# A change to a kernel

A Trainium2 kernel in raw Bass. Each change is traced through the code before it is run; then its result is given, and at the end why.

## The inputs

From the reference program:

~~~python
D_MODEL = 1024
BATCH = 1
SEQ = 1024
DEPTH = 2
DEC_BATCH = 1
DEC_SEQ = 256
PAST_LEN = 128
N_EVEN = (DEPTH + 1) // 2
N_ODD = DEPTH // 2
D_FF = 4 * D_MODEL
EPS = 1e-6
GDN_HEADS = 4
GDN_DK = 128
GDN_DV = 128
GDN_CONV = 5
GDN_CHUNK = 64
GDN_W = GDN_HEADS * GDN_DV
GDN_COLS = 4 * GDN_W + 4 * GDN_HEADS
RWKV_HEADS = 8
RWKV_N = 64
RWKV_W = RWKV_HEADS * RWKV_N
RWKV_DECAY_LORA = 64
RWKV_AAA_LORA = 64
RWKV_GATE_LORA = 128
RWKV_LN_EPS = 64e-5
RWKV_COLS = 3 * RWKV_W + 2 * RWKV_DECAY_LORA + 2 * RWKV_AAA_LORA + RWKV_GATE_LORA
P_EVEN = GDN_COLS + RWKV_COLS
MLA_HEADS = 8
MLA_Q_LORA = 256
MLA_KV_LORA = 128
MLA_NOPE = 128
MLA_ROPE = 64
MLA_V = 128
ROPE_BASE = 10000.0
Q_BLOCK = 128
P_ODD = MLA_Q_LORA + MLA_KV_LORA + MLA_ROPE
kernel_name = 'hybrid_gdn_rwkv7_mla_encoder'
~~~

The reference program's inputs, by name, type and shape:

~~~text
x_prompt: float32 [1, 1024, 1024]
x_sample: float32 [1, 256, 1024]
norm_mix_pre: float32 [2, 1024]
norm_mix_post: float32 [2, 1024]
norm_ffn_pre: float32 [2, 1024]
norm_ffn_post: float32 [2, 1024]
w_ff1: float32 [2, 1024, 4096]
w_ff2: float32 [2, 4096, 1024]
w_in_even: float32 [1, 1024, 3984]
w_out_even: float32 [1, 1024, 1024]
gdn_conv: float32 [1, 5, 1536]
gdn_A_log: float32 [1, 2, 4]
gdn_dt_bias: float32 [1, 2, 4]
gdn_o_norm: float32 [1, 128]
rwkv_mu: float32 [1, 2, 1920]
rwkv_w0: float32 [1, 2, 512]
rwkv_w2: float32 [1, 2, 64, 512]
rwkv_a0: float32 [1, 2, 512]
rwkv_a2: float32 [1, 2, 64, 512]
rwkv_g2: float32 [1, 128, 512]
rwkv_k_k: float32 [1, 512]
rwkv_k_a: float32 [1, 512]
rwkv_r_k: float32 [1, 8, 64]
rwkv_ln_g: float32 [1, 512]
rwkv_ln_b: float32 [1, 512]
w_in_odd: float32 [1, 1024, 448]
mla_q_norm: float32 [1, 256]
mla_w_q_b: float32 [1, 256, 1536]
mla_kv_norm: float32 [1, 128]
mla_w_kv_b: float32 [1, 128, 2048]
w_out_odd: float32 [1, 1024, 1024]
~~~

## The kernel

This version passes the check below. Parts that the changes do not touch are left out, as marked.

~~~python
import math
from contextlib import ExitStack
import numpy as np
import concourse.bass as bass
from concourse import mybir
F32 = mybir.dt.float32
F32R = mybir.dt.float32r
ACT = mybir.ActivationFunctionType
ALU = mybir.AluOpType
AX = mybir.AxisListType
P = 128
D = 1024
KB = D // P
T_PROMPT, T_SAMPLE = 1024, 256
NT = T_PROMPT + T_SAMPLE
TILES = NT // P
TILES_P = T_PROMPT // P
D_FF = 4 * D
EPS = 1e-6
GH, GD = 4, 128
# ... lines 21 to 32 left out
SPAN = T_PROMPT + PAD + T_SAMPLE
PIECES = ((0, 512), (512, 512), (1024, 256))
LEVELS = 7
MH, NOPE, ROPE, MV = 8, 128, 64, 128
Q_LORA, KV_LORA = 256, 128
def bc(ap, n):
    return ap.unsqueeze(2).broadcast_to([ap.shape[0], ap.shape[1], n])
def bcm(ap, m):
    return ap.unsqueeze(1).broadcast_to([ap.shape[0], m, ap.shape[1]])
class Chain:
    def __init__(self, eng, sem, i=None, per=0, before=0):
        self.eng, self.sem, self.i, self.per, self.before, self.n = eng, sem, i, per, before, 0
    def __call__(self, ins):
        self.n += 1
        ins.then_inc(self.sem, 1)
        self.eng.wait_ge(self.sem, self.n if self.i is None else self.i * self.per + (self.before + self.n))
    def done(self):
        assert self.i is None or self.n == self.per, (self.sem, self.n, self.per)
class Env:
    def __init__(self, nc, stack, tag):
        self.nc, self.stack, self.tag, self.made = nc, stack, tag, []
    def sb(self, name, shape, dtype=F32):
        return self.stack.enter_context(self.nc.sbuf_tensor(f"{self.tag}_{name}", shape, dtype))
    def pair(self, name, shape):
        return [self.sb(f"{name}_{part}", shape, F32R) for part in ("high", "low")]
    def banks(self, n):
        return [self.stack.enter_context(self.nc.psum_tensor(f"{self.tag}_bank{i}", [P, 512], F32)) for i in range(n)]
    def sem(self, name):
        sem = self.sems.enter_context(self.nc.semaphore(f"{self.tag}_{name}"))
        self.made.append(sem)
        return sem
# ... lines 64 to 67 left out
    pe.matmul(out, stationary[0], moving[1], start=False, stop=False)
    return pe.matmul(out, stationary[1], moving[0], start=False, stop=stop)
def both(pair, *index):
    return tuple(part[index] for part in pair)
def residual_norm(nc, E, x_src, x_dst, hT, ident, X, g_post, g_pre):
# ... lines 73 to 87 stand in the diff
    def of(views, t):
        return views[0][:, t, :] if t < TILES_P else views[1][:, t - TILES_P, :]
    def col(v, t):
        return v[:, t:t + 1]
    def part(t):
        return slice(None), slice(None), slice(t * P, (t + 1) * P)
    with nc.Block() as block:
        @block.sync
        def _(sp):
# ... lines 97 to 110 stand in the diff
                    if t + AHEAD < TILES:
                        load(t + AHEAD)
                    sp.dma_start(of(x_dst, t), X[:, t, :]).then_inc(stored, 16)
                sp.wait_ge(stored, 16 * TILES)
            else:
                for t in range(1, TILES):
                    if t >= AHEAD:
                        sp.wait_ge(loaded[t % AHEAD], 16 * (t // AHEAD))
                    load(t)
# ... lines 120 to 126 stand in the diff
                if mixed:
# ... lines 128 to 134 stand in the diff
                act.wait_ge(turned, t + 1)
                act.activation(hT[0][part(t)], ps[t % 2][:, :, :], ACT.Copy).then_inc(high_done, 1)
            act.wait_ge(eps_set, 1)
            for t in range(-2, TILES):
                if mixed and t + 2 < TILES:
                    mix_root_of(t + 2)
                if pre and 0 <= t + 1 < TILES:
                    x_root_of(t + 1)
                if pre and t >= 0:
# ... lines 144 to 149 stand in the diff
                    pool.wait_ge(mix_scaled, t + 1)
                    pool.tensor_tensor(X[:, t, :], X[:, t, :], x_old[t % AHEAD][:, :], ALU.add).then_inc(x_updated, 1)
        @block.vector
        def _(dve):
            def mixer(t):
                dve.wait_ge(mix_root, t + 1)
                dve.reciprocal(col(rc1, t), col(rt1, t)).then_inc(mix_inverse, 1)
                dve.wait_ge(mix_inverse, t + 1)
                dve.scalar_tensor_tensor(X[:, t, :], X[:, t, :], col(rc1, t), gpost[:, :], ALU.mult, ALU.mult).then_inc(mix_scaled, 1)
            def rows(t):
                dve.wait_ge(x_root, t + 1)
                dve.reciprocal(col(rc2, t), col(rt2, t)).then_inc(x_inverse, 1)
                dve.wait_ge(x_inverse, t + 1)
                if t >= 2:
                    dve.wait_ge(turned, t - 1)
                dve.scalar_tensor_tensor(h[t % 2][:, :], X[:, t, :], col(rc2, t), gpre[:, :], ALU.mult, ALU.mult).then_inc(h_ready, 1)
            def low(t):
# ... lines 167 to 173 stand in the diff
                if pre and 0 <= t + 1 < TILES:
                    rows(t + 1)
                if pre and t >= 0:
# ... lines 177 to 182 stand in the diff
                    if t >= 2:
                        pe.wait_ge(low_done, t - 1)
                    for k in range(KB):
                        last = pe.transpose(ps[t % 2][:, k, :], h[t % 2][:, k * P:(k + 1) * P], ident[:, :])
                    last.then_inc(turned, 1)
def in_proj_fm(nc, E, hT, w_in, first_col, turns, dst, weights, conv):
# ... lines 189 to 194 left out
    mixed = [E.sb(f"mixed{j}", [P, SPAN]) for j in range(3)]
# ... lines 196 to 200 left out
        E.sem(n) for n in ("w_high", "w_low", "multiplied", "copied", "taps_done", "silu_done", "dve_chain", "zeroed",
                           "taps_loaded", "setup_chain"))
# ... lines 203 to 206 left out
    with nc.Block() as block:
        @block.sync
        def _(sp):
# ... lines 210 to 214 left out
            def store(i, j):
                sp.wait_ge(silu_done if conv else taps_done, 3 * i + j + 1 + (0 if conv else CREDIT))
                blk = dst[bass.ds(i * 3 + j, 1)].rearrange("b p n -> p b n")
                sp.dma_start(blk[:, :, 0:T_PROMPT], mixed[j][:, 0:T_PROMPT].unsqueeze(1)).then_inc(stored[j], 16)
                sp.dma_start(blk[:, :, T_PROMPT:NT], mixed[j][:, T_PROMPT + PAD:SPAN].unsqueeze(1)).then_inc(stored[j], 16)
# ... lines 220 to 231 left out
        def _(pe):
            with pe.Fori(0, turns) as i:
                for j in range(3):
                    pe.wait_ge(w_low, 3 * i + j + 1)
                    for q, (t0, n) in enumerate(PIECES):
                        pe.wait_ge(copied, 9 * i + 3 * j + q + 1)
                        for k in range(KB):
                            last = product(pe, bank[BANK[3 * j + q]][:, 0:n], both(w[j], slice(None), k),
                                           both(hT, slice(None), k, slice(t0, t0 + n)), k == 0, k == KB - 1)
# ... lines 241 to 248 left out
        def silu(act, i, j):
            act.wait_ge(taps_done, 3 * i + j + 1 + CREDIT)
            act.activation(mixed[j][:, :], mixed[j][:, :], ACT.Silu).then_inc(silu_done, 1)
        @block.scalar
        def _(act):
            act.wait_ge(zeroed, 3)
            act.sem_inc(copied, CREDIT)
            def high(i, j):
                act.wait_ge(w_loaded[j], 16 * i + 16)
                act.activation(w[j][0][:, :, :], w_raw[j][:, :, :], ACT.Copy).then_inc(w_high, 1)
            def turn(i, more):
                for j in range(3):
                    act.wait_ge(taps_done, 3 * i + j + 1)
                    for q, (t0, n) in enumerate(PIECES):
                        act.wait_ge(multiplied, 9 * i + 3 * j + q + 1)
                        at = PAD + t0 if q < 2 else PAD + t0 + PAD
                        act.activation(padded[j][:, at:at + n], bank[BANK[3 * j + q]][:, 0:n], ACT.Copy).then_inc(copied, 1)
                    if more:
                        high(i + 1, j)
                    if conv and j > 0:
                        silu(act, i, j - 1)
                if conv:
                    silu(act, i, 2)
            for j in range(3):
                high(0, j)
            with act.Fori(0, turns - 1) as i:
                turn(i, True)
            turn(turns - 1, False)
        @block.vector
        def _(dve):
# ... lines 279 to 290 left out
            with dve.Fori(0, turns) as i:
                link = Chain(dve, dve_chain, i, 3 * (n_taps - 1))
                for j in range(3):
# ... lines 294 to 296 left out
                    out = mixed[j][:, :].unsqueeze(1)
                    for u in range(n_taps):
                        src = padded[j][:, PAD - reach + u:PAD - reach + u + SPAN].unsqueeze(1)
# ... lines 300 to 307 left out
def in_proj_tm(nc, E, hT, w_in, gates, z_dst):
# ... lines 309 to 314 left out
        E.sem(n) for n in ("w_loaded", "w_high", "w_low", "multiplied", "silu_done", "ab_done"))
    stored = [E.sem(f"stored{j}") for j in range(2)]
    with nc.Block() as block:
# ... lines 318 to 326 left out
        def _(pe):
            for t in range(TILES):
# ... lines 329 to 331 left out
                for half, (c0, n) in enumerate(((0, GW), (GW, n_ab))):
                    for k in range(KB):
                        if t + half == 0:
                            pe.wait_ge(w_low, k + 1)
                        last = product(pe, bank[2 * (t % 4) + half][:, 0:n], both(hT, slice(None), k, slice(t * P, (t + 1) * P)),
                                       both(w, slice(None), k, slice(c0, c0 + n)), k == 0, k == KB - 1)
# ... lines 338 to 357 left out
def feed_forward(nc, E, hT, acc, w1, w2):
    GB = 2
    GROUPS = D_FF // (GB * P)
    NQ = len(PIECES)
# ... lines 362 to 370 left out
        E.sem(n) for n in ("w1_loaded", "w2_loaded", "w1_high", "w1_low", "w2_high", "w2_low", "up_product", "relu_done",
                           "squared", "f_high", "f_low", "down_product", "added", "zeroed"))
# ... lines 373 to 377 left out
    with nc.Block() as block:
# ... lines 379 to 411 left out
        def _(act):
# ... lines 413 to 417 left out
            def group(i, more):
                def high(u):
                    q, b = UNITS[u]
                    t0, n = PIECES[q]
                    act.wait_ge(squared, UP * i + u + 1 + 2)
                    act.activation(f[0][:, b, t0:t0 + n], square[u % 2][:, 0:n], ACT.Copy).then_inc(f_high, 1)
# ... lines 424 to 454 left out
        def _(dve):
# ... lines 456 to 460 left out
            with dve.Fori(0, GROUPS) as i:
                def low(u):
                    q, b = UNITS[u]
                    t0, n = PIECES[q]
                    dve.wait_ge(f_high, UP * i + u + 1)
                    dve.tensor_tensor(f[1][:, b, t0:t0 + n], square[u % 2][:, 0:n], f[0][:, b, t0:t0 + n].bitcast(F32),
                                      ALU.subtract).then_inc(f_low, 1)
# ... lines 468 to 481 left out
def prepare_tokens(nc, E, ins, ident, eps, gates, rates, conv_fm, shift_fm, fm_both, fm_dir, tm_both, tm_dir):
# ... lines 483 to 486 left out
    squares = two("squares", [P, 3 * GH, P])
# ... lines 488 to 519 left out
    def blocks(ap):
# ... lines 521 to 525 left out
    with nc.Block() as block:
        @block.sync
        def _(sp):
# ... lines 529 to 534 left out
            def reload_rk(n):
                if n + 2 < TILES:
                    sp.wait_ge(s["from_k"], 4 * n + 4)
                    sp.wait_ge(s["low"], 2 * n + 2)
# ... lines 539 to 545 left out
            sp.dma_start(a_log[:, :], ins["gdn_A_log"].rearrange("n d h -> (n d h)").partition_broadcast(P)).then_inc(s["rate_params"], 16)
            sp.dma_start(dt[:, :], ins["gdn_dt_bias"].rearrange("n d h -> (n d h)").partition_broadcast(P)).then_inc(s["rate_params"], 16)
# ... lines 548 to 590 left out
        def _(pe):
            def turn(n):
                j = n % 2
                pe.wait_ge(qkv_loaded[j], 16 * (n // 2) + 16)
                pe.wait_ge(rk_loaded[j], 16 * (n // 2) + 16)
                if n == 1:
                    pe.wait_ge(s["turned_out"], 2)
                elif n >= 2:
                    pe.wait_ge(s["normal"], 3 * (n - 2) + 3)
                for k in range(GH):
                    pe.transpose(bank[V_BANK[0]][:, k * P:(k + 1) * P], qkv[j][:, 2 * GH + k, :], ident[:, :])
                for k in range(RB):
                    last = pe.transpose(bank[V_BANK[1]][:, k * P:(k + 1) * P], rk[j][:, 2 * RB + k, :], ident[:, :])
                last.then_inc(s["turned"], 1)
# ... lines 605 to 621 left out
            def gate(n):
                pe.wait_ge(s["low"], 2 * n + 2)
# ... lines 624 to 674 left out
        def _(act):
            def squares_qk(n):
# ... lines 677 to 681 left out
                act.activation(squares[j][:, 0:2 * GH, :], qkv[j][:, 0:2 * GH, :], ACT.Square).then_inc(s["squared"], 1)
                act.activation(th[j][:, :], rk[j][:, 12, :], ACT.Tanh).then_inc(s["low"], 1)
                act.wait_ge(s["from_k"], 4 * n + 1)
                act.activation(squares[j][:, 2 * GH:3 * GH, :], kk_raw[j][:, :, :], ACT.Square).then_inc(s["squared"], 1)
# ... lines 686 to 693 left out
            def sigmoids(n):
                j = n % 2
                act.activation(sg[j][:, :], rk[j][:, 14, :], ACT.Sigmoid).then_inc(s["low"], 1)
# ... lines 697 to 833 left out
def mix_scopes(nc, phase, dram, ins, acc, gates, ident, conv_fm, shift_fm, z_tm, stop):
# ... lines 835 to 838 left out
    with ExitStack() as own:
        def sb(name, shape):
            return own.enter_context(nc.sbuf_tensor(name, shape, F32))
# ... lines 842 to 849 left out
def recurrences(nc, E, ins, ident, rates, shift_fm, fm_both, fm_dir, tm_both, tm_dir, out):
    G, GR = 6, 4
# ... lines 852 to 856 left out
    AHEAD = 3
# ... lines 858 to 862 left out
    X = [Xp[quad[g]][:, slot[g], :, :] for g in range(G)]
# ... lines 864 to 943 left out
    def mixed_halves(pair, m, first, h=None):
        n, rows = 1 << m, pair[:, :, :, :]
        at, blocks = (0, GR * P // (2 * n)) if h is None else (h * P, P // (2 * n))
# ... lines 947 to 961 left out
    with nc.Block() as block:
        @block.sync
        def _(sp):
# ... lines 965 to 976 left out
            def load_dir(d, i, o):
                t = tile(d, i, o)
                sp.dma_start(td[d][:, :].unsqueeze(1), tm_dir[d][bass.ds(t, 1)].rearrange("o p n -> p o n")).then_inc(dir_in[d], 16)
# ... lines 980 to 1008 left out
        def _(pe):
# ... lines 1010 to 1054 left out
            def turn(i, n, d, src):
                if n > 0:
                    pe.wait_ge(s["turned_out"], 4 * i + n)
                for k in range(RB):
                    last = pe.transpose(ps[:, 0, k * P:(k + 1) * P], src[d][:, k, :], ident[:, :])
                last.then_inc(s["turned"], 1)
# ... lines 1061 to 1285 left out
        def _(act):
# ... lines 1287 to 1315 left out
            def turned(i, n, d, part):
                act.wait_ge(s["turned"], 4 * i + n + 1)
                act.activation(BK[d][:, part, :], ps[:, 0, :], ACT.Copy).then_inc(s["turned_out"], 1)
# ... lines 1319 to 1480 left out
        def _(dve):
# ... lines 1482 to 1575 left out
            def one_turn(i, more):
# ... lines 1577 to 1590 left out
                for d in range(2):
                    flat = S_r[d][:, :, :, :].rearrange("p k a n -> p k (a n)")
                    scaled = dve.tensor_tensor(flat, flat, bc(e_neg[d][:, :, start_col[d]], P), ALU.mult)
# ... lines 1594 to 1649 left out
def gate_and_project(nc, E, ins, ident, mix, z_tm, tm_both, w_out):
# ... lines 1651 to 1665 left out
    params, eps_set, centred, squared, summed, rooted, inverse, dve_chain, act_chain, pool_chain, used_g, used_r = (
        E.sem(n) for n in ("params", "eps_set", "centred", "squared", "summed", "rooted", "inverse", "dve_chain",
                           "act_chain", "pool_chain", "used_g", "used_r"))
    w_high, w_low_dve, w_low_pool, turned, high_done, low_done, multiplied, done = (
        E.sem(n) for n in ("w_high", "w_low_dve", "w_low_pool", "turned", "high_done", "low_done", "multiplied", "done"))
# ... lines 1671 to 1678 left out
    with nc.Block() as block:
        @block.sync
        def _(sp):
            def load(t):
                j = t % 2
                sp.dma_start(z[j][:, :], z_tm[t]).then_inc(loaded[j], 16)
                sp.dma_start(gb[j][:, :, :].rearrange("p a n -> p (a n)"), tm_both[t][:, 3 * GW:5 * GW]).then_inc(loaded[j], 16)
            sp.dma_start(o_norm[:, :], ins["gdn_o_norm"][0].partition_broadcast(P)).then_inc(params, 16)
            sp.dma_start(ln_g[:, :], ins["rwkv_ln_g"][0].partition_broadcast(P)).then_inc(params, 16)
            sp.dma_start(ln_b[:, :], ins["rwkv_ln_b"][0].partition_broadcast(P)).then_inc(params, 16)
# ... lines 1689 to 1698 left out
        def _(pe):
            def turn(t):
                pe.wait_ge(used_r, t + 1)
                pe.wait_ge(used_g, t + 1)
                if t >= 2:
                    pe.wait_ge(low_done, t - 1)
                for k in range(KB):
                    last = pe.transpose(ps[t % 2][:, k // 4, (k % 4) * P:(k % 4 + 1) * P], mix[:, t, k * P:(k + 1) * P], ident[:, :])
                last.then_inc(turned, 1)
            turn(0)
            for t in range(TILES):
                if t + 1 < TILES:
                    turn(t + 1)
                pe.wait_ge(low_done, t + 1)
# ... lines 1713 to 1725 left out
        def _(act):
            def square(t):
# ... lines 1728 to 1730 left out
                act.activation(sq[t % 2][:, :], mix[:, t, :], ACT.Square).then_inc(squared, 1)
# ... lines 1732 to 1737 left out
            def high(t):
                act.wait_ge(turned, t + 1)
                if t >= 2:
                    act.wait_ge(multiplied, t - 1)
                act.activation(halves(mT[t % 2][0]), ps[t % 2][:, :, :], ACT.Copy).then_inc(high_done, 1)
# ... lines 1743 to 1745 left out
            act.wait_ge(eps_set, 2)
# ... lines 1747 to 1782 left out
        def _(dve):
# ... lines 1784 to 1808 left out
            def low(t):
                dve.wait_ge(high_done, t + 1)
                dve.tensor_tensor(halves(mT[t % 2][1]), ps[t % 2][:, :, :], halves(mT[t % 2][0]).bitcast(F32),
                                  ALU.subtract).then_inc(low_done, 1)
            dve.memset(eps_g[:, :], EPS).then_inc(eps_set, 1)
            dve.memset(eps_r[:, :], LN_EPS).then_inc(eps_set, 1)
# ... lines 1815 to 1833 left out
def latents(nc, E, ins, hT, spare, ql, kvl, kvlT, krA, krB, tables, row_scale, raw_weights):
    n_cols = Q_LORA + KV_LORA + ROPE
    half = ROPE // 2
# ... lines 1837 to 1853 left out
    (ones_loaded, tables_loaded, gains_loaded, weights_loaded, eps_set, w_high, w_low, swap_high, swap_low, multiplied,
     squared, q_high, q_low, raw_out, sums, rooted, row_rooted, row_inverse, row_done, inverse, normal, kv_high, kv_low,
     terms, turned, kr_high, kr_done, zeroed) = (
        E.sem(n) for n in ("ones_loaded", "tables_loaded", "gains_loaded", "weights_loaded", "eps_set", "w_high", "w_low",
# ... lines 1858 to 1860 left out
    NQ = len(PIECES)
# ... lines 1862 to 1869 left out
    with nc.Block() as block:
# ... lines 1871 to 1885 left out
        def _(pe):
            def blocks(q):
# ... lines 1888 to 1918 left out
        def _(act):
            def take(q, b):
# ... lines 1921 to 1924 left out
                act.activation(sq[:, b, 0:n], place(q, b), ACT.Square).then_inc(squared, 1)
# ... lines 1926 to 1937 left out
            def high(q):
                act.wait_ge(normal, q + 1)
                act.activation(kvl[0][:, piece(q)], kvlT[:, piece(q)], ACT.Copy).then_inc(kv_high, 1)
            act.wait_ge(eps_set, 1)
# ... lines 1942 to 1959 left out
            act.wait_ge(kv_high, NQ)
# ... lines 1961 to 1965 left out
        def _(dve):
# ... lines 1967 to 1998 left out
            def low(q):
                dve.wait_ge(kv_high, q + 1)
                dve.tensor_tensor(kvl[1][:, piece(q)], kvlT[:, piece(q)], kvl[0][:, piece(q)].bitcast(F32),
                                  ALU.subtract).then_inc(kv_low, 1)
            dve.memset(eps[:, :], EPS).then_inc(eps_set, 1)
# ... lines 2004 to 2017 left out
            for q in range(1, NQ):
# ... lines 2019 to 2021 left out
                low(q - 1)
                rope(q)
            normalize(NQ - 1)
            low(NQ - 1)
            dve.wait_ge(kr_done, NQ)
            dve.wait_ge(row_done, NQ)
            dve.wait_ge(kv_low, NQ)
def load_head_weights(sp, ins, raw_weights, head, sem):
    half = ROPE // 2
# ... lines 2031 to 2040 left out
def attend(nc, E, ins, ident, ql, kvl, kvlT, krA, krB, tables, row_scale, raw_weights, out):
    NQ = len(PIECES)
    ORDER = (0, 1, 2, 3, 8, 9, 4, 5, 6, 7)
    ALL = MH * TILES
    GROUP = 2
    GROUPS = ALL // GROUP
# ... lines 2047 to 2054 left out
    LAG = 3
    w_sm = [E.sb(f"w_sm{j}", [P, T_PROMPT]) for j in range(LAG + 1)]
    wT = [E.pair(f"wT{j}", [P, TILES_P, GROUP * P]) for j in range(2)]
    mx, neg, total, inv = (E.sb(n, [P, ALL]) for n in ("mx", "neg", "total", "inv"))
    ps = E.stack.enter_context(nc.psum_tensor(f"{E.tag}_ps", [P, 8, 512], F32))
    SCORES, TURN, OUT, SIDE = (0, 2), 4, 6, 7
    loaded = [E.sem(f"loaded{j}") for j in range(2)]
    (rows_turned, rows_high, rows_low, w_flipped, w_flipped_out, wa_product, wa_high, wa_low, wrope_high, wrope_low,
     qa_product, qa_high, qa_low, qr_product, qr_terms, qr_turned, qr_high, qr_low) = (
        E.sem(n) for n in ("rows_turned", "rows_high", "rows_low", "w_flipped", "w_flipped_out", "wa_product", "wa_high",
                           "wa_low", "wrope_high", "wrope_low", "qa_product", "qa_high", "qa_low", "qr_product", "qr_terms",
                           "qr_turned", "qr_high", "qr_low"))
    scored, largest, shifted, exped, inverse, scaled, turned, high_done, low_done, weighted, written = (
        E.sem(n) for n in ("scored", "largest", "shifted", "exped", "inverse", "scaled", "turned", "high_done", "low_done",
                           "weighted", "written"))
# ... lines 2070 to 2081 left out
    def turned_keys(n):
        nk = keys(n)[1]
        return ps[:, TURN:TURN + 2, :].rearrange("p a n -> p (a n)")[:, 0:nk].rearrange("p (b n) -> p b n", n=P)
    def weights(n, part):
        at = n % GROUP
        return wT[(n // GROUP) % 2][part][:, 0:keys(n)[1] // P, at * P:(at + 1) * P]
    def row_tiles(i):
        return slice(4 * i, min(4 * i + 4, TILES))
# ... lines 2090 to 2092 left out
    with nc.Block() as block:
# ... lines 2094 to 2100 left out
        def _(pe):
            def flip(g):
                j = g % 2
                if g >= 2:
                    pe.wait_ge(loaded[j], LOADED * (g // 2))
                    pe.wait_ge(qr_terms, 2 * NQ * g)
# ... lines 2107 to 2118 left out
            def project(g, q):
                if g == 0:
                    if q == 2:
                        pe.wait_ge(qr_terms, 2)
                elif q == 1:
                    pe.wait_ge(qa_low, NQ * g + 1)
                elif q == 2:
                    pe.wait_ge(qr_terms, 2 * NQ * g + 4)
# ... lines 2127 to 2129 left out
                for k in range(2):
                    last = product(pe, ps[:, side(g, "qa", q), 0:n], both(wa, slice(None), k),
                                   both(ql, slice(None), k, slice(t0, t0 + n)), k == 0, k == 1)
                last.then_inc(qa_product, 1)
            def project_rope(g, q):
# ... lines 2135 to 2139 left out
                elif q == 1:
                    pe.wait_ge(qr_terms, 2 * NQ * g + 2)
                else:
                    pe.wait_ge(qa_low, NQ * g + (2 if q == 0 else 3))
                t0, n = PIECES[q]
                for k in range(2):
                    last = product(pe, ps[:, side(g, "qr", q), 0:n], both(wrope, slice(None), k),
                                   both(ql, slice(None), k, slice(t0, t0 + n)), k == 0, k == 1)
                last.then_inc(qr_product, 1)
            def scores(n):
                h, t = n // TILES, tile(n)
                k0, nk = keys(n)
                queries = slice(t * P, (t + 1) * P)
                if t in (0, 4, 8):
                    pe.wait_ge(qa_low, NQ * h + t // 4 + 1)
                    pe.wait_ge(qr_low, NQ * h + t // 4 + 1)
                if n == 0:
                    pe.wait_ge(rows_low, 2)
                elif n == 1:
                    pe.wait_ge(qr_terms, 4)
# ... lines 2160 to 2162 left out
                for c in range(0, nk, 512):
                    width = min(512, nk - c)
                    o = ps[:, SCORES[n % 2] + c // 512, 0:width]
                    source = slice(k0 + c, k0 + c + width)
                    product(pe, o, both(qa[h % 2], slice(None), queries), both(kvl, slice(None), source), True, False)
# ... lines 2168 to 2170 left out
            def turn(n):
                pe.wait_ge(scaled, n + 1)
                if n >= 1:
                    pe.wait_ge(low_done, n)
                else:
                    pe.wait_ge(qa_low, NQ)
                to = turned_keys(n)
# ... lines 2178 to 2194 stand in the diff
                    last = pe.transpose(row_part(i)[:, t - r.start, :], kvlT[:, t * P:(t + 1) * P], ident[:, :])
                last.then_inc(rows_turned, 1)
            flip(0)
            absorb(0)
# ... lines 2199 to 2206 stand in the diff
                        project_rope(0, 2)
                        project(0, 2)
                    if g < MH:
                        if at == 0:
                            flip(g)
                        elif at == 1:
                            absorb(g)
                        elif at in (2, 3, 6):
# ... lines 2215 to 2224 stand in the diff
                if g >= 2:
                    act.wait_ge(loaded[g % 2], LOADED * (g // 2))
                if g > 0:
                    act.wait_ge(qr_product, NQ * g)
# ... lines 2229 to 2237 left out
            def queries(g, q):
                t0, n = PIECES[q]
                act.wait_ge(qa_product, NQ * g + q + 1)
# ... lines 2241 to 2243 left out
            def rope_queries(g, q):
                t0, n = PIECES[q]
                act.wait_ge(qr_turned, NQ * g + q + 1)
# ... lines 2247 to 2249 left out
            def exps(n):
                act.wait_ge(shifted, n + 1)
                if n > LAG:
                    act.wait_ge(turned, n - LAG)
                act.activation(w_sm[n % (LAG + 1)][:, 0:keys(n)[1]], score_row(n), ACT.Exp, bias=neg[:, n:n + 1],
                               scale=row_scale[:, tile(n):tile(n) + 1], accum_out=total[:, n:n + 1]).then_inc(exped, 1)
            def high(n):
                i = n // GROUP
                act.wait_ge(turned, n + 1)
                if i >= 2:
                    act.wait_ge(weighted, i - 1)
                act.activation(weights(n, 0), turned_keys(n), ACT.Copy).then_inc(high_done, 1)
            def write(i):
                h, t = GROUP * i // TILES, tile(GROUP * i)
                act.wait_ge(weighted, i + 1)
                act.activation(out[:, t:t + GROUP, h * P:(h + 1) * P],
                               ps[:, OUT, 0:GROUP * P].rearrange("p (a n) -> p a n", n=P), ACT.Copy).then_inc(written, 1)
# ... lines 2267 to 2270 left out
            flipped(0)
            absorbed(0)
            queries(0, 0)
            rope_queries(0, 0)
# ... lines 2275 to 2280 stand in the diff
                    if n == 1:
                        rope_queries(0, 1)
                        queries(0, 2)
                    if n == 2:
                        rope_queries(0, 2)
                    if g < MH:
# ... lines 2287 to 2289 left out
                        elif at == 1:
                            absorbed(g)
                        if at in (5, 6, 8):
                            rope_queries(g, (5, 6, 8).index(at))
# ... lines 2294 to 2301 stand in the diff
            def turn_queries(g, q):
                n = PIECES[q][1]
                pool.wait_ge(qr_terms, 2 * NQ * g + 2 * q + 2)
                if g + q > 0:
                    pool.wait_ge(qr_low, NQ * g + q)
                pool.tensor_tensor(rot[:, 0:n], term[0][:, 0:n], term[1][:, 0:n], ALU.add).then_inc(qr_turned, 1)
            def scale(n):
                nk = keys(n)[1]
                pool.wait_ge(inverse, n + 1)
                pool.tensor_tensor(w_sm[n % (LAG + 1)][:, 0:nk], w_sm[n % (LAG + 1)][:, 0:nk], inv[:, n:n + 1].broadcast_to([P, nk]),
# ... lines 2312 to 2314 left out
            for n in range(ALL):
# ... lines 2316 to 2322 left out
        def _(dve):
# ... lines 2324 to 2331 left out
            def queries(g, q):
                t0, n = PIECES[q]
                dve.wait_ge(qa_high, NQ * g + q + 1)
                dve.tensor_tensor(qa[g % 2][1][:, t0:t0 + n], ps[:, side(g, "qa", q), 0:n],
                                  qa[g % 2][0][:, t0:t0 + n].bitcast(F32), ALU.subtract).then_inc(qa_low, 1)
            def rope_terms(g, q):
                t0, n = PIECES[q]
                dve.wait_ge(qr_product, NQ * g + q + 1)
                if g + q > 0:
                    dve.wait_ge(qr_turned, NQ * g + q)
                for u in range(2):
                    at = slice(u * ROPE, (u + 1) * ROPE)
                    dve.tensor_tensor(term[u][:, 0:n], ps[at, side(g, "qr", q), 0:n], tables[at, t0:t0 + n],
                                      ALU.mult).then_inc(qr_terms, 1)
            def rope_queries(g, q):
                t0, n = PIECES[q]
                dve.wait_ge(qr_high, NQ * g + q + 1)
                dve.tensor_tensor(qr[g % 2][ROPE:P, t0:t0 + n], rot[:, 0:n], qr[g % 2][0:ROPE, t0:t0 + n].bitcast(F32),
                                  ALU.subtract).then_inc(qr_low, 1)
            def shift(n):
                dve.wait_ge(scored, n + 1)
                dve.reduce_max(mx[:, n:n + 1], score_row(n), AX.X).then_inc(largest, 1)
# ... lines 2354 to 2359 left out
            def low(n):
                dve.wait_ge(high_done, n + 1)
                dve.tensor_tensor(weights(n, 1), turned_keys(n), weights(n, 0).bitcast(F32), ALU.subtract).then_inc(low_done, 1)
# ... lines 2363 to 2365 left out
                                  ALU.subtract).then_inc(rows_low, 1)
            split_rope_weights(0)
            absorbed(0)
            rope_terms(0, 0)
            queries(0, 0)
# ... lines 2371 to 2376 stand in the diff
                        rope_terms(0, n + 1)
                        queries(0, n + 1)
                    if g < MH:
                        if at == 0:
                            split_rope_weights(g)
# ... lines 2382 to 2384 left out
                            queries(g, (2, 3, 6).index(at))
                        if at in (5, 6, 8):
                            rope_queries(g, (5, 6, 8).index(at))
                        if at in (4, 5, 7):
                            rope_terms(g, (4, 5, 7).index(at))
# ... lines 2390 to 2397 stand in the diff
        return [stack.enter_context(nc.sbuf_tensor(f"{name}_{part}", shape, F32R)) for part in ("high", "low")]
    def one(name, shape, dtype=F32):
        return stack.enter_context(nc.sbuf_tensor(name, shape, dtype))
    raw_weights = [[one(f"{name}{j}", shape) for j in range(2)]
                   for name, shape in (("wq", [P, 2, NOPE]), ("wk", [P, NOPE]), ("wr", [P, 2, 2, ROPE]))]
# ... lines 2403 to 2405 left out
def project_latent(nc, E, ins, ident, mix, w_out):
    CHUNKS = 4
    PER = KB // CHUNKS
    w_raw = E.sb("w_raw", [P, KB, D])
    w = E.pair("w", [P, KB, D])
    wv, wvT = E.sb("wv", [P, MH, MV]), E.sb("wvT", [P, MH, KV_LORA])
    mT = [E.pair(f"mT{j}", [P, D]) for j in range(2)]
    ps = [E.stack.enter_context(nc.psum_tensor(f"{E.tag}_ps{j}", [P, 2, 512], F32)) for j in range(4)]
    w_loaded = [E.sem(f"w_loaded{c}") for c in range(CHUNKS)]
    wv_loaded, flipped, flipped_out, w_product, w_high, w_low, high_done, low_done, multiplied, done = (
        E.sem(n) for n in ("wv_loaded", "flipped", "flipped_out", "w_product", "w_high", "w_low", "high_done", "low_done",
# ... lines 2417 to 2419 left out
    with nc.Block() as block:
# ... lines 2421 to 2428 left out
        def _(pe):
# ... lines 2430 to 2445 left out
            for t in range(TILES):
                pe.wait_ge(low_done, t + 1)
                if t >= 2:
                    pe.wait_ge(done, t - 1)
                for half in range(2):
                    for h in range(MH):
                        if t + half == 0:
                            pe.wait_ge(w_low, h + 1)
                        last = product(pe, ps[2 + t % 2][:, half, :], both(mT[t % 2], slice(None), slice(h * P, (h + 1) * P)),
                                       both(w, slice(None), h, slice(half * 512, (half + 1) * 512)), h == 0, h == MH - 1)
                last.then_inc(multiplied, 1)
        @block.scalar
        def _(act):
            def high(t):
                if t >= 2:
                    act.wait_ge(multiplied, t - 1)
                act.activation(mT[t % 2][0][:, :], mix[:, t, :], ACT.Copy).then_inc(high_done, 1)
            high(0)
            high(1)
# ... lines 2465 to 2470 left out
            for t in range(TILES):
                act.wait_ge(multiplied, t + 1)
                act.activation(two(mix[:, t, :]), ps[2 + t % 2][:, :, :], ACT.Copy).then_inc(done, 1)
                if t + 2 < TILES:
                    high(t + 2)
            act.wait_ge(done, TILES)
        @block.vector
        def _(dve):
            def low(t):
                dve.wait_ge(high_done, t + 1)
                dve.tensor_tensor(mT[t % 2][1][:, :], mix[:, t, :], mT[t % 2][0][:, :].bitcast(F32), ALU.subtract).then_inc(low_done, 1)
            low(0)
            low(1)
# ... lines 2484 to 2486 left out
            for t in range(2, TILES):
                low(t)
            dve.wait_ge(low_done, TILES)
# ... lines 2490 to 2495 left out
def program(nc, ins, outs, stop=99):
# ... lines 2497 to 2500 left out
    with ExitStack() as whole:
        def scope(tag):
            stack = ExitStack()
            E = Env(nc, stack, tag)
            E.sems = whole
            return stack, E
        _, top = scope("top")
        top.stack = whole
        acc = top.sb("acc", [P, TILES, D])
# ... lines 2510 to 2520 left out
        def phase(tag, f, *args, **kw):
            stack, E = scope(tag)
            with stack:
                E.sems = stack
# ... lines 2525 to 2527 left out
        x_tm = dram("x", [TILES, P, D]).rearrange("t p d -> p t d")
        x_mid = (x_tm[:, 0:TILES_P, :], x_tm[:, TILES_P:TILES, :])
        x_out = token_tiles(*outs)
        def pair(stack, name):
            return [stack.enter_context(nc.sbuf_tensor(f"{name}_{part}", [P, KB, NT], F32R)) for part in ("high", "low")]
# ... lines 2533 to 2593 left out
    at = np.concatenate([np.arange(T_PROMPT), np.arange(T_SAMPLE)]).astype(np.float32)
# ... lines 2595 to 2612 left out
~~~

## The check

Each version is built for the chip and then run in the instruction-level simulator with its race detector on. The run must end, and the outputs must be finite and agree with the reference within bounds. A version can fail by a data race, a semaphore race, a deadlock, NaN or inf, wrong values, a read of memory that it has not written, or a refusal by the build. The simulator fills memory that was never written with NaN and refuses most reads of bytes that still belong to an earlier tile.

## Change 1, to the kernel above

~~~diff
--- before.py
+++ after.py
@@ -73,15 +73,18 @@
     mixed, pre = g_post is not None, g_pre is not None
     AHEAD = 3
     x_old = [E.sb(f"x_old{j}", [P, D]) for j in range(AHEAD)]
-    gpost, gpre = E.sb("gpost", [P, D]), E.sb("gpre", [P, D])
+    gain_in = [g for g in (g_post, g_pre) if g is not None]
+    gain_row, one_row = E.sb("gain_row", [1, len(gain_in), D]), E.sb("one_row", [1, P])
+    gain_ps = [E.stack.enter_context(nc.psum_tensor(f"{E.tag}_gain{i}", [P, D], F32)) for i in range(len(gain_in))]
+    gpost, gpre = gain_ps[0], gain_ps[-1]
     eps = E.sb("eps", [P, 1])
     h = [E.sb(f"h{j}", [P, D]) for j in range(2)]
-    squares = [E.sb(f"squares{u}", [P, D]) for u in range(2)]
+    squares = E.sb("squares", [P, D])
     sq1, rt1, rc1, sq2, rt2, rc2 = (E.sb(n, [P, TILES]) for n in ("sq1", "rt1", "rc1", "sq2", "rt2", "rc2"))
     ps = [E.stack.enter_context(nc.psum_tensor(f"{E.tag}_ps{j}", [P, KB, P], F32)) for j in range(2)]
-    (gains, eps_set, mix_squares, mix_root, mix_inverse, mix_scaled, x_updated, x_squares, x_root, x_inverse, h_ready,
+    (row_loaded, one_set, gains, eps_set, mix_squares, mix_root, mix_inverse, mix_scaled, x_updated, x_squares, x_root, x_inverse, h_ready,
      turned, high_done, low_done) = (
-        E.sem(n) for n in ("gains", "eps_set", "mix_squares", "mix_root", "mix_inverse", "mix_scaled", "x_updated",
+        E.sem(n) for n in ("row_loaded", "one_set", "gains", "eps_set", "mix_squares", "mix_root", "mix_inverse", "mix_scaled", "x_updated",
                            "x_squares", "x_root", "x_inverse", "h_ready", "turned", "high_done", "low_done"))
     loaded = [E.sem(f"loaded{j}") for j in range(AHEAD)]
     stored = E.sem("stored")
@@ -97,14 +100,12 @@
             def load(t):
                 dst = x_old[t % AHEAD][:, :] if mixed else X[:, t, :]
                 sp.dma_start(dst, of(x_src, t)).then_inc(loaded[t % AHEAD], 16)
+            load(0)
+            for i, g in enumerate(gain_in):
+                sp.dma_start(gain_row[:, i, :], g.unsqueeze(0)).then_inc(row_loaded, 16)
             if mixed:
-                sp.dma_start(gpost[:, :], g_post.partition_broadcast(P)).then_inc(gains, 16)
-                for t in range(AHEAD):
+                for t in range(1, AHEAD):
                     load(t)
-            if pre:
-                if not mixed:
-                    load(0)
-                sp.dma_start(gpre[:, :], g_pre.partition_broadcast(P)).then_inc(gains, 16)
             if mixed:
                 for t in range(TILES):
                     sp.wait_ge(x_updated, t + 1)
@@ -120,7 +121,7 @@
         @block.scalar
         def _(act):
             def mix_root_of(t):
-                act.activation(squares[0][:, :], X[:, t, :], ACT.Square, accum_out=col(sq1, t)).then_inc(mix_squares, 1)
+                act.activation(squares[:, :], X[:, t, :], ACT.Square, accum_out=col(sq1, t)).then_inc(mix_squares, 1)
                 act.wait_ge(mix_squares, t + 1)
                 act.activation(col(rt1, t), col(sq1, t), ACT.Sqrt, bias=eps[:, :], scale=1.0 / D).then_inc(mix_root, 1)
             def x_root_of(t):
@@ -128,7 +129,7 @@
                     act.wait_ge(x_updated, t + 1)
                 else:
                     act.wait_ge(loaded[t % AHEAD], 16 * (t // AHEAD) + 16)
-                act.activation(squares[1][:, :], X[:, t, :], ACT.Square, accum_out=col(sq2, t)).then_inc(x_squares, 1)
+                act.activation(squares[:, :], X[:, t, :], ACT.Square, accum_out=col(sq2, t)).then_inc(x_squares, 1)
                 act.wait_ge(x_squares, t + 1)
                 act.activation(col(rt2, t), col(sq2, t), ACT.Sqrt, bias=eps[:, :], scale=1.0 / D).then_inc(x_root, 1)
             def high(t):
@@ -144,6 +145,7 @@
                     high(t)
         @block.gpsimd
         def _(pool):
+            pool.memset(one_row[:, :], 1.0).then_inc(one_set, 1)
             if mixed:
                 for t in range(TILES):
                     pool.wait_ge(loaded[t % AHEAD], 16 * (t // AHEAD) + 16)
@@ -167,7 +169,7 @@
                 dve.wait_ge(high_done, t + 1)
                 dve.tensor_tensor(hT[1][part(t)], ps[t % 2][:, :, :], hT[0][part(t)].bitcast(F32), ALU.subtract).then_inc(low_done, 1)
             dve.memset(eps[:, :], EPS).then_inc(eps_set, 1)
-            dve.wait_ge(gains, 16 * (mixed + pre))
+            dve.wait_ge(gains, len(gain_in))
             for t in range(-2, TILES):
                 if mixed and t + 2 < TILES:
                     mixer(t + 2)
@@ -177,6 +179,13 @@
                     low(t)
         @block.tensor
         def _(pe):
+            pe.wait_ge(one_set, 1)
+            pe.wait_ge(row_loaded, 16 * len(gain_in))
+            for i in range(len(gain_in)):
+                for half in range(2):
+                    at = slice(half * 512, (half + 1) * 512)
+                    last = pe.matmul(gain_ps[i][:, at], one_row[:, :], gain_row[:, i, at], start=True, stop=True)
+                last.then_inc(gains, 1)
             if pre:
                 for t in range(TILES):
                     pe.wait_ge(h_ready, t + 1)
@@ -2178,17 +2187,20 @@
                 for b in range(keys(n)[1] // P):
                     last = pe.transpose(to[:, b, :], w_sm[n % (LAG + 1)][:, b * P:(b + 1) * P], ident[:, :])
                 last.then_inc(turned, 1)
-            def weigh(i):
+            def weigh(i, part):
                 k0, nk = keys(GROUP * i)
-                pe.wait_ge(low_done, GROUP * i + GROUP)
-                if i >= 1:
-                    pe.wait_ge(written, i)
-                else:
-                    pe.wait_ge(qr_terms, 2 * NQ)
-                for b in range(nk // P):
+                blocks = nk // P
+                if part == 0:
+                    pe.wait_ge(low_done, GROUP * i + GROUP)
+                    if i >= 1:
+                        pe.wait_ge(written, i)
+                    else:
+                        pe.wait_ge(qr_terms, 2 * NQ)
+                for b in range(part * blocks // 2, (part + 1) * blocks // 2):
                     last = product(pe, ps[:, OUT, 0:GROUP * P], both(kv_rows, slice(None), k0 // P + b),
-                                   both(wT[i % 2], slice(None), b), b == 0, b == nk // P - 1)
-                last.then_inc(weighted, 1)
+                                   both(wT[i % 2], slice(None), b), b == 0, b == blocks - 1)
+                if part == 1:
+                    last.then_inc(weighted, 1)
             for i in range(3):
                 r = row_tiles(i)
                 for t in range(r.start, r.stop):
@@ -2199,8 +2211,10 @@
             for q in range(2):
                 project_rope(0, q)
                 project(0, q)
-            for n in range(ALL + LAG + 1):
+            for n in range(ALL + LAG + GROUP):
                 g, at = n // TILES + 1, n % TILES
+                if LAG <= n < ALL + LAG:
+                    turn(n - LAG)
                 if n < ALL:
                     scores(n)
                     if n == 0:
@@ -2215,10 +2229,8 @@
                             project(g, (2, 3, 6).index(at))
                         elif at in (4, 5, 7):
                             project_rope(g, (4, 5, 7).index(at))
-                if n >= LAG + GROUP and n % GROUP == 1:
-                    weigh((n - LAG - GROUP) // GROUP)
-                if LAG <= n < ALL + LAG:
-                    turn(n - LAG)
+                if n > LAG:
+                    weigh((n - LAG - 1) // GROUP, (n - LAG - 1) % GROUP)
         @block.scalar
         def _(act):
             def split_rope_weights(g):
@@ -2275,6 +2287,8 @@
             queries(0, 1)
             for n in range(ALL + LAG + 2):
                 g, at = n // TILES + 1, n % TILES
+                if LAG <= n < ALL + LAG:
+                    high(n - LAG)
                 if n >= LAG + GROUP + 1 and n % GROUP == 0:
                     write((n - LAG - GROUP - 1) // GROUP)
                 if n < ALL:
@@ -2294,8 +2308,6 @@
                         if at in (2, 3, 6):
                             queries(g, (2, 3, 6).index(at))
                     exps(n)
-                if LAG <= n < ALL + LAG:
-                    high(n - LAG)
             act.wait_ge(written, GROUPS)
         @block.gpsimd
         def _(pool):
@@ -2371,6 +2383,8 @@
             rope_queries(0, 0)
             for n in range(ALL + LAG):
                 g, at = n // TILES + 1, n % TILES
+                if n >= LAG:
+                    low(n - LAG)
                 if n < ALL:
                     shift(n)
                     if n < 2:
@@ -2390,8 +2404,6 @@
                     invert(n)
                     if n < 2:
                         rope_queries(0, n + 1)
-                if n >= LAG:
-                    low(n - LAG)
             dve.wait_ge(low_done, ALL)
 def latent_tensors(nc, stack, spare):
     def pair(name, shape):
~~~

### Trace

1. Hunks in order.
- `residual_norm` allocations: SBUF `gpost`/`gpre` give way to `gain_row` [1, n, D], `one_row` [1, 128] and PSUM `gain_ps`. `squares` shrinks to one buffer. New semaphores `row_loaded` and `one_set`.
- `sync`: `load(0)` comes first, then one DMA per gain row on `row_loaded`.
- `scalar`: both Square activations write the same `squares`.
- `gpsimd`: memset of `one_row`, increments `one_set`.
- `vector`: the wait on `gains` becomes `len(gain_in)`.
- `tensor`: a matmul per gain and half into `gain_ps`, increments `gains`.
- `attend`, `weigh(i, part)`: the block loop is split in two halves. Only part 1 increments `weighted`.
- PE loop: range becomes `ALL + LAG + GROUP`, `turn(n - LAG)` moves to the front, `weigh` runs on each trip with `n > LAG`.
- ACT loop: `high(n - LAG)` moves to the front.
- DVE loop: `low(n - LAG)` moves to the front.

2. PSUM size in `residual_norm`. Each `gain_ps` is 1024 fp32 = 4 KiB = 2 banks, at most two of them: 4 banks. Each `ps[j]` is 8·128 fp32 = 4 KiB, two of them: 4 banks. The total is 8 of 8 banks. `attend` allocates `[P, 8, 512]` for itself, so no PSUM tensor stays alive across phases. It fits. Each matmul half covers 512 fp32, exactly one bank, within the one-bank limit of the Trainium skill's PSUM page.

3. Who writes the matmul operands? `one_row` is written by `pool.memset(...).then_inc(one_set, 1)` and PE waits `one_set` at 1. `gain_row[:, i, :]` is [1, 1024], and `g.unsqueeze(0)` on a vector that was previously given to `partition_broadcast` is also [1, 1024]. PE waits `row_loaded` at 16·len(gain_in), 16 or 32, the full total, so a mixture of partial DMA increments cannot satisfy it early. The contraction is over one partition: the output is 1.0·gain on 128 partitions. With `start=True` in every bank, nothing stale is added.

4. Does DVE read the gains too early? Each gain adds 1 to `gains` from its second half. With two gains DVE waits for 2, with one gain for 1. Matmuls complete in program order, so the first halves have landed as well. With only `g_pre`, `gain_ps[-1]` is `gain_ps[0]`, the right tensor; with only `g_post`, `gpost` is the same one. In `scalar_tensor_tensor`, X is in SBUF and the gain is the only PSUM tensor input, which is legal. Afterwards PE writes only the `ps` banks, disjoint from the gain banks. No bank conflict arises.

5. Single `squares`: can the second Square overlap the first? `mix_root_of` issues `act.wait_ge(mix_squares, t + 1)` directly after its Square, and `x_root_of` waits `x_squares` in the same way. Every write has completed before the next one is issued. The contents are never read. Closed.

6. SP loads. In the mixed case, tiles 0, 1 and 2 are each loaded once. Otherwise tile 0 is loaded here and the kept loop starts at 1, so every tile is loaded once. Closed.

7. `attend` constants: MH = 8, TILES = 10, ALL = 80, LAG = 3, GROUP = 2, GROUPS = 40.
First trips on PE: n=3 does `turn(0)`, then `scores(3)`. n=4 does `turn(1)`, `scores(4)`, `weigh(0, 0)`, which waits `low_done` at 2 and `qr_terms` at 6. DVE issues `low(1)` first in its trip 4, after ACT's `high(1)`, first in ACT trip 4, which waits `turned` at 2, given by PE's `turn(1)`. `qr_terms` reaches 6 by DVE's trip 1. No cycle is found. n=5 does `weigh(0, 1)` and raises `weighted` to 1. ACT n=6 does `write(0)`, waiting for `weighted` 1.

8. Middle trip, n=24: PE does `turn(21)`, waiting `low_done` at 21. DVE's `low(20)` is in its trip 23. Then `scores(24)`, then `weigh(10, 0)`, waiting `low_done` at 22 and `written` at 10. `low(21)` follows `high(21)` in trip 24, and this follows the `turn(21)` just issued. `write(9)` is at ACT trip 24 and waits `weighted` at 10, given by `weigh(9, 1)` at PE trip 23. `high(21)` has i=10 and waits `weighted` at 9, given by `weigh(8, 1)` at trip 21. ACT's `exps(24)` waits `turned` at 21, given in PE trip 23. The order holds.

9. Block split. With `blocks` = 8 the halves are 0..3 and 4..7; with 2 they are 0 and 1. `b == 0` falls in part 0, `b == blocks - 1` in part 1. The group in bank OUT = 6 stays open across the next `turn` (banks 4, 5) and `scores` (banks 0 to 3) and side products, whose steady bank is SIDE = 7. A `start=True` clears bits only in its own bank. `side` itself is in lines left out, but the kept wait on `qr_terms` 6 still precedes `weigh`'s first write of OUT. `wT` reuse waits for part 1's increment, which covers both halves. Closed.

10. Last trips. `range(ALL + LAG + GROUP)` = range(85), so n runs to 84. The old range was 84 trips, last n = 83, with `weigh((83 - 5) // 2)` = `weigh(39)`. Now n=82 gives `weigh(39, 0)` and n=83 gives `weigh((83 - 4) // 2, 79 % 2)` = `weigh(39, 1)`. All 40 groups are finished there. What does n=84 do? `turn` is off, since 84 is not below 83. `scores` is off. `if n > LAG` holds, so `weigh(80 // 2, 80 % 2)` = `weigh(40, 0)` is emitted.

11. Can `weigh(40, 0)` proceed? It issues `pe.wait_ge(low_done, GROUP * i + GROUP)` = `low_done` ≥ 82. `low_done` is raised by 1 in each `low(n)`. DVE runs `range(ALL + LAG)` with `if n >= LAG: low(n - LAG)`, giving `low(0)` to `low(79)`: 80 increments. DVE's own final wait is `low_done` at ALL = 80. Nothing raises it to 82. The body of `keys` is left out, but the wait does not depend on it: a tile index taken modulo TILES simply gives the first tile again. PE stands at this wait for ever and its block never ends.

12. Other tails: ACT range 85 gives `write(39)` at n=84, waiting `weighted` 40, which `weigh(39, 1)` supplied. So ACT and DVE finish and only PE is left stuck.

13. Weighing. The gain broadcast, the single `squares`, the moved turns and the split groups close with their waits. The certain fault is the one extra PE trip, `weigh(40, 0)`, which waits for 82 on a semaphore whose total is 80, on every schedule. No earlier fault was found on the printed lines, so the forecast is a hang in `attend`.

Verdict before the run: it deadlocks (chance of passing: 3 in 100).

### Result

The version deadlocked.

~~~text
DeadlockException: Deadlock detected!
simulate(): machine quiescent with 5 timeline(s) still parked — deadlock:
  The program has branches, so an instruction said to be still to come may never run.
  Core 0: PE is stuck at I-13328 (EventSemaphore, just before kernel.py:67): attend_low_done (Sem224) is 80 and must be >= 82. Everything found on this core that adds to it has run; DVE I-15190 (TensorTensor, kernel.py:2374) is the last in program order.
  Core 0: PL is stuck at I-15206 (EventSemaphore, just after kernel.py:2323): barrier_Pool_Activation_PE_DVE_SP_gather (Sem96) is 3 and must be >= 4. PE I-15199 (Drain, just after kernel.py:69) would add 1, but comes 14 instructions after I-13328, where PE is stuck; 36 more instructions would add to it.
  Core 0: SP is stuck at I-15204 (EventSemaphore, just before kernel.py:2507): barrier_Pool_Activation_PE_DVE_SP_release (Sem97) is 0 and must be >= 1. PL I-15207 (EventSemaphore) would add 4, but comes 1 instruction after I-15206, where PL is stuck; 9 more instructions would add to it.
  Core 0: DVE is stuck at I-15202 (EventSemaphore, just after kernel.py:2374): barrier_Pool_Activation_PE_DVE_SP_release (Sem97) is 0 and must be >= 1. PL I-15207 (EventSemaphore) would add 4, but comes 1 instruction after I-15206, where PL is stuck; 9 more instructions would add to it.
  ... the rest is left out
~~~

## Trying a fix

Steps 10 and 11 found this fault: PE is stuck where `attend_low_done` is 80 and must be >= 82, which is the wait in `weigh(40, 0)`, emitted on trip n=84. A repair has to end the PE loop after `weigh(39, 1)`; the bound `range(ALL + LAG + GROUP)` is the line at fault.

~~~diff
--- before.py
+++ after.py
@@ -2212,5 +2212,5 @@
                 project_rope(0, q)
                 project(0, q)
-            for n in range(ALL + LAG + GROUP):
+            for n in range(ALL + LAG + 1):
                 g, at = n // TILES + 1, n % TILES
                 if LAG <= n < ALL + LAG:
~~~

With 84 trips the last is n=83, which emits `weigh(39, 1)` and the 40th increment of `weighted`; its operands were covered by the wait for 80 in `weigh(39, 0)` at n=82. `write(39)` then follows on ACT. No new memory or semaphore is added. The risk left is a second fault that the build or the race detector meets only now, such as the gain tiles in PSUM or a moved wait in left-out lines. Chance of passing: 85 in 100.

The patched version passed the check.

The run confirms that the shorter PE range ends the deadlock and that no further fault shows in the simulator; the patched version was not run on a chip. The patch cures the fault: it drops the surplus trip, adds no wait and gives up no part of the change. An upper bound in the guard, `if LAG < n <= ALL + LAG`, would be another place. No run tested the other hunks one by one.

## Why change 1 failed

A wait above a semaphore's final total never ends, whatever the schedule. The rule follows from the meaning of `wait_ge` and from the code's counts. Before the change, `range(ALL + LAG + 1)` stopped at n = 83, and `n % GROUP == 1` let `weigh` run on odd trips only, so its last call was `weigh(39)`. A chip would hang too; the Trainium skill's page on debugging hangs names unsatisfiable semaphore waits as a cause. Not run on a chip.

The trace in hindsight. The forecast was right. Steps 10 and 11 decided it, and the passing run with the shorter range bears out the surplus call. Step 12 is false in "only PE is left stuck": the simulator counts 5 parked timelines, and DVE, PL and SP are shown waiting on the closing barrier behind PE. Step 2's lifetime claim about PSUM rested on partly omitted code. Step 9's steady SIDE bank rested on left-out lines, and step 11's modulo remark about `keys` was a guess that the finding did not need. The patched version keeps the gain matmuls, the single `squares`, the moved `turn`, `high` and `low`, and the split `weigh`, so its pass shows no fault behind the doubts of steps 2 and 9, but only for these parts together and in the simulator. It does not test the remark about `keys`, since `weigh(40, 0)` is no longer emitted.

To carry over. When the range of a software-pipelined loop or the guard or index of one of its stages changes, recompute that stage's last index from the new code, and compare its wait with the total increments its producer makes.
